# A change to a kernel

A Trainium2 kernel in Tile. Each change is traced through the code before it is run; then its result is given, and at the end why.

## The inputs

From the reference program:

~~~python
D_MODEL = 2048
BATCH = 1
SEQ = 256
DEPTH = 2
N_A = DEPTH // 2
N_B = DEPTH - N_A
EPS = 1e-6
D_FF = 4 * D_MODEL
GLA_HEADS = 4
GLA_DK = (D_MODEL // 2) // GLA_HEADS
GLA_DV = D_MODEL // GLA_HEADS
GLA_GATE_RANK = 16
GLA_GATE_TAU = 16.0
GLA_CHUNK = 64
GLA_QK = GLA_HEADS * GLA_DK
GLA_VV = GLA_HEADS * GLA_DV
GLA_IN = 2 * GLA_QK + 2 * GLA_VV + GLA_GATE_RANK
SWA_HEAD_DIM = 64
SWA_Q_HEADS = D_MODEL // SWA_HEAD_DIM
SWA_KV_HEADS = SWA_Q_HEADS // 8
SWA_GROUP = SWA_Q_HEADS // SWA_KV_HEADS
SWA_WINDOW = 128
SWA_BLOCK = 128
kernel_name = "yoco_gla_swa_sink_hybrid"
_drawn_inputs = setup_inputs
def setup_inputs(seed: int = 0) -> dict:
    key = jax.random.key(seed)
    ks = jax.random.split(key, 20)
    n = jax.random.normal
    f = jnp.float32
    D = D_MODEL
    kvw = SWA_KV_HEADS * SWA_HEAD_DIM
    return {
        "x": n(ks[0], (BATCH, SEQ, D), f),
        "norm_mix": 1.0 + 0.02 * n(ks[1], (DEPTH, D), f),
        "norm_mlp": 1.0 + 0.02 * n(ks[2], (DEPTH, D), f),
        "mlp_w1": n(ks[3], (DEPTH, D, D_FF), f) * D ** -0.5,
        "mlp_w2": n(ks[4], (DEPTH, D_FF, D), f) * D_FF ** -0.5,
        "a_w_in": n(ks[5], (N_A, D, GLA_IN), f) * D ** -0.5,
        "a_w_g2": n(ks[6], (N_A, GLA_GATE_RANK, GLA_QK), f) * GLA_GATE_RANK ** -0.5,
        "a_b_g": 0.1 * n(ks[7], (N_A, GLA_QK), f),
        "a_g_o": 1.0 + 0.02 * n(ks[8], (N_A, GLA_DV), f),
        "a_w_o": n(ks[9], (N_A, GLA_VV, D), f) * GLA_VV ** -0.5,
        "kv_norm": 1.0 + 0.02 * n(ks[10], (D,), f),
        "kv_w_k": n(ks[11], (D, kvw), f) * D ** -0.5,
        "kv_w_v": n(ks[12], (D, kvw), f) * D ** -0.5,
        "kv_g_k": 1.0 + 0.02 * n(ks[13], (SWA_HEAD_DIM,), f),
        "b_w_q": n(ks[14], (N_B, D, SWA_Q_HEADS * SWA_HEAD_DIM), f) * D ** -0.5,
        "b_g_q": 1.0 + 0.02 * n(ks[15], (N_B, SWA_HEAD_DIM), f),
        "b_sinks": 0.5 * n(ks[16], (N_B, SWA_Q_HEADS), f),
        "b_w_o": n(ks[17], (N_B, SWA_Q_HEADS * SWA_HEAD_DIM, D), f) * D ** -0.5,
    }
def setup_inputs(seed=0):
    import zlib
    import numpy as np
    out = dict(_drawn_inputs(seed))
    spreads = {}
    factors = {'a_g_o': 5.132, 'kv_norm': 8.0, 'kv_g_k': 8.0, 'b_g_q': 8.0, 'b_sinks': 34.54}
    for name, (base, spread) in spreads.items():
        noise = np.random.default_rng([zlib.crc32(name.encode()), seed]).standard_normal(out[name].shape)
        drawn = base * np.exp(spread * noise) if base else spread * noise
        out[name] = __import__('jax').numpy.asarray(drawn.astype(out[name].dtype))
    for name, factor in factors.items():
        out[name] = (out[name] * factor).astype(out[name].dtype)
    return out
~~~

## The kernel

This version passes the check below. Parts that the changes do not touch are left out, as marked.

~~~python
from contextlib import ExitStack
import concourse.bass as bass
import concourse.tile as tile
from concourse import mybir
from concourse.masks import make_identity
from concourse._compat import with_exitstack
F32 = mybir.dt.float32
F32R = mybir.dt.float32r
I32 = mybir.dt.int32
AF = mybir.ActivationFunctionType
ALU = mybir.AluOpType
AX = mybir.AxisListType
PSUM = bass.MemoryType.PSUM
P = 128
T = 256
NT = T // P
D = 2048
KT = D // P
C = 512
NC4 = D // C
EPS = 1e-6
H = 4
DK = 256
DV = 512
RANK = 16
TAU = 16.0
GLR0 = 6144
LEVELS = (64, 32, 16, 8, 4, 2, 1)
HD = 64
NEG = -1.0e30
WS = 3
WHL = 4
WPRI = 60
QPRI = 100
LV = 2
WARM = 11
CS = 13
RS = 4
MX = 2
# ... lines 40 to 45 stand in the diff
def yoco_kernel(ctx: ExitStack, tc: tile.TileContext, x, norms, mlp_w1, mlp_w2, a_w_in, w_glr, w_gate, a_g_o, a_w_o,
                kv_w_k, kv_w_v, kv_g_k, b_w_q, b_g_q, b_sinks, b_w_o, out):
    nc = tc.nc
    const = ctx.enter_context(tc.tile_pool(name="const", bufs=1))
    xp = ctx.enter_context(tc.tile_pool(name="xp", bufs=NC4))
    actp = ctx.enter_context(tc.tile_pool(name="actp", bufs=8))
    wp = ctx.enter_context(tc.tile_pool(name="wp", bufs=2))
    sm = ctx.enter_context(tc.tile_pool(name="sm", bufs=2))
    ps = {tag: ctx.enter_context(tc.tile_pool(name=f"ps_{tag}", bufs=n, space=PSUM))
          for tag, n in (("tp", 2), ("ms", 2), ("acc", 4))}
    def bank(shape, tag, dtype=F32):
        return ps[tag].tile(shape, dtype, name=tag, tag=tag)
    def small():
        return bank([P, C], "ms")
    due, now = {}, [0]
    def later(n, fn):
        due.setdefault(now[0] + n, []).append(fn)
    def tick():
        now[0] += 1
        for fn in due.pop(now[0], ()):
            fn()
    def mm(o, l, r, start=True, stop=True, **kw):
        nc.tensor.matmul(o, lhsT=l, rhs=r, start=start, stop=stop, **kw)
    ident = const.tile([P, P], F32, name="ident")
    make_identity(nc, ident)
    identr = const.tile([P, P], F32R, name="identr")
    nc.vector.tensor_copy(out=identr, in_=ident)
    ones = const.tile([P, P], F32, name="ones")
    nc.gpsimd.memset(ones, 1.0)
    gT = const.tile([P, 5 * KT], F32, name="gT")
    dmas = []
    with tc.high_priority(offset=WPRI):
        dmas.append(nc.scalar.dma_start(out=gT, in_=norms))
    G_MIX0, G_MIX1, G_MLP0, G_MLP1, G_KV = (gT[:, KT * i:KT * (i + 1)] for i in range(5))
    idle = bank([P, P], "ms")
    for _ in range(WARM):
        mm(idle, ones, ones)
    warm = const.tile([P, 1], F32, name="warm")
    mhalf = const.tile([P, 8], F32, name="mhalf")
    nc.gpsimd.memset(mhalf, -0.5)
    def halve(ws, o=C, n=2):
        whs = [wp.tile([P, 2, C], F32R, name="wh", tag="wh", bufs=WHL) for _ in range(2)]
        wl = wp.tile([P, 4, C], F32R, name="wl", tag="wl", bufs=WS)
        with tc.high_priority(offset=WPRI):
            for k in range(0, 4, n):
                wh = whs[k // 2]
                js, ks = slice(k % 2, k % 2 + n), slice(k, k + n)
                w = ws[k // 2] if isinstance(ws, list) else ws[:, ks, :o]
                nc.scalar.copy(out=wh[:, js, :o], in_=w)
                nc.vector.tensor_sub(out=wl[:, ks, :o], in0=w, in1=wh.bitcast(F32)[:, js, :o])
        return [(whs[k // 2][:, k % 2], wl[:, k]) for k in range(4)]
    def split_w(parts, step=4):
        ws = wp.tile([P, 4, C], F32, name="ws", tag="ws", bufs=WS)
        with tc.high_priority(offset=WPRI):
# ... lines 100 to 110 left out
    def gemm_mov(src, act, evac, step=4):
        accs = []
        def run(kq):
            if kq == 0:
                accs.extend(bank([P, C], "acc") for _ in range(NT))
            halves = split_w(src(kq), step)
            ah, al, _ = act[kq]
            for k in range(4):
                wh, wl = halves[k]
                for t in reversed(range(NT)):
                    tt = slice(t * P, (t + 1) * P)
                    st, sp = kq == 0 and k == 0, kq == 3 and k == 3
                    mm(accs[t], ah[:, k, tt], wh, st, False, skip_group_check=True)
                    mm(accs[t], ah[:, k, tt], wl, False, False, skip_group_check=True)
                    mm(accs[t], al[:, k, tt], wh, False, sp, skip_group_check=True)
                if k == 1:
                    tick()
            tick()
            if kq == 3:
                for t in reversed(range(NT)):
                    evac(t, accs[t])
        return run
    def gemm_sta(src, act, evac, widths=(P, P, P, P), first=None):
        nf = len(widths)
        accs = []
        def run(kq):
            if kq == 0:
                accs.extend(bank([P, 2, T], "acc") for _ in range((nf + 1) // 2))
            halves = first(kq, src(kq)[0]) if first else split_w(src(kq))
            ah, al, _ = act[kq]
            for k in range(4):
                wh, wl = halves[k]
                order = [(u, f) for f in range(nf) for u in (0, 2, 1)]
                if first and kq == k == 0:
                    order = [(u, f) for u in range(3) for f in range(nf)]
                for u, f in order:
                    w, a = ((wh, ah), (wh, al), (wl, ah))[u]
                    mm(accs[f // 2][:widths[f], f % 2, :], w[:, f * P:f * P + widths[f]], a[:, k],
                       kq == k == u == f % 2 == 0, kq == k == 3 and u == 1, skip_group_check=True)
                if k == 1:
                    tick()
            tick()
            if kq == 3:
                for b, acc in enumerate(accs):
                    evac(b, acc)
        return run
    wide_tags = [("acc",) * 4, ("tp", "ms", "tp", "ms")]
    def gemm_wide(src, act, evac):
# ... lines 159 to 161 left out
        def run(kq):
            if kq == 0:
                accs.extend(bank([P, 2, T], tag) for tag in tags)
            halves = split_w(src(kq))
            ah, _, a = act[kq]
            order = [(k, f) for k in range(4) for f in range(4)]
            if kq == 0:
                order = [(k, 2 * h + f) for h in range(2) for k in range(4) for f in range(2)]
            for i, (k, f) in enumerate(order):
                wh, wl = (w[:, f * P:(f + 1) * P] for w in halves[k])
                mm(accs[f].rearrange("p u t -> p (u t)"), wh, a[:, k].rearrange("p u t -> p (u t)"),
                   kq == 0 and k == 0, False, skip_group_check=True)
                mm(accs[f][:, 1], wl, ah[:, k], False, kq == 3 and k == 3, skip_group_check=True)
                if i == 7:
                    tick()
            tick()
            if kq == 3:
                for f in range(4):
                    evac(f, accs[f])
        return run
    class Seven:
        def __init__(self, block, act, es, wx, wy=None):
            self.at, self.act, self.wx, self.banks = block, act, wx, {}
            self.es, self.wy = es, wy
        def block(self, i, j):
            return self.at(i, j).rearrange("(k p) n -> p k n", p=P)
        def use(self, b):
            if b in self.banks:
                return self.banks[b], False
            self.banks[b] = bank([P, C], "tp" if b == "D" else "acc")
            return self.banks[b], True
        def load(self, i, j, ws=None):
            if ws is None:
                ws = wp.tile([P, 4, C], F32, name="ws", tag="ws", bufs=WS)
# ... lines 196 to 198 left out
        def load_x(self, i, j, more=True):
            with tc.high_priority(offset=WPRI):
                for n in range(2):
                    o, a = self.wx[n], self.block(i, j)[:, 2 * n:2 * n + 2]
                    if more:
# ... lines 204 to 233 left out
        def run(self, after, order="1 21 3 7 31 e 5 20 30 6 2 4"):
            self.late = "a" in order
            for step in order.split():
                if step == "a":
                    after["a"](self.banks["A"])
                elif len(step) == 2:
                    i, j = int(step[0]), int(step[1])
                    self.plain(i, j, *("EF" if j else "AC"))
                else:
                    (self.ef if step == "e" else getattr(self, "p" + step))(after)
        def p1(self, after):
# ... lines 245 to 247 left out
            after["p1"](p)
# ... lines 249 to 251 left out
        def p7(self, after):
            b12 = self.load(0, 1)
            with tc.high_priority(offset=WPRI):
                nc.vector.tensor_add(out=b12, in0=b12, in1=self.y)
            after["p7"](self.product("C", self.op(3), b12))
        def ef(self, after):
            after["ef"](self.banks["E"], self.banks["F"])
        def p5(self, after):
            p = self.product("D", self.op(0), self.wx)
            self.load_x(1, 1)
            after["p5"](p)
        def p6(self, after):
            after["p56"](self.product("D", self.op(1), self.wx))
        def p2(self, after):
# ... lines 266 to 272 left out
        def p4(self, after):
            after["c"](self.product("C", self.token(1, 1), self.wx))
    def go_all(run):
        for kq in range(4):
            run(kq)
# ... lines 278 to 280 left out
    def scaled(act, kt, src, gcol):
        ah, al, _ = act
        h = nc.scalar.activation(out=ah[:, kt], in_=src, func=AF.Copy, scale=gcol)
        l = nc.vector.scalar_tensor_tensor(out=al[:, kt], in0=src, scalar=gcol, in1=ah.bitcast(F32)[:, kt],
# ... lines 285 to 289 left out
    def along(rb, r):
        pt = small()
# ... lines 292 to 295 left out
        nc.scalar.copy(out=rb, in_=pt[:, :T])
# ... lines 297 to 303 left out
    def first_piece(c, ap):
        act0.append(new_act())
        ws = wp.tile([P, 4, C], F32, name="ws", tag="ws", bufs=WS)
        whs = [wp.tile([P, 2, C], F32R, name="wh", tag="wh", bufs=WHL) for _ in range(2)]
        wl = wp.tile([P, 4, C], F32R, name="wl", tag="wl", bufs=WS)
# ... lines 309 to 324 left out
        def cast(k):
            with behind(last):
                wh = whs[k // 2][:, k % 2]
                h = nc.scalar.copy(out=wh, in_=ws[:, k])
# ... lines 329 to 339 left out
        else:
# ... lines 341 to 349 left out
            with behind([tail[nc.scalar]]):
                last[:] = [nc.scalar.copy(out=warm, in_=ones[:, 0:1])]
        with tc.high_priority(offset=WPRI):
# ... lines 353 to 359 left out
    gp = ga.enter_context(tc.tile_pool(name="gp", bufs=1))
# ... lines 361 to 364 left out
    def square_x(c):
        if c % 2 == 0:
            sqx.append(actp.tile([P, 2, 4, T], F32, name="sqx", tag="act"))
        nc.scalar.activation(out=sqx[c // 2][:, c % 2], in_=xt[c], func=AF.Square)
# ... lines 369 to 374 left out
    def norm_x():
        pt = small()
# ... lines 377 to 380 left out
    def rstd_x():
        for c in range(NC4):
            later(2 + c // 2, lambda c=c: square_x(c))
        later(5, sum_x)
        later(9, norm_x)
        later(10, lambda: along(rb, rstd))
        later(10, lambda: nc.scalar.mul(out=rbq, in_=rb, mul=DK ** -0.5))
    g2 = ga.enter_context(tc.tile_pool(name="g2", bufs=2))
# ... lines 389 to 409 left out
    def load_gate():
        wg = g2.tile([P, 1024], F32, name="wg", tag="mlev")
        nc.gpsimd.dma_start(out=wg, in_=w_gate)
        nc.scalar.copy(out=wgh, in_=wg)
        nc.vector.tensor_sub(out=wgl, in0=wg, in1=wgh.bitcast(F32))
    def glr(acc, n):
        ws = wp.tile([P, KT, P], F32, name="ws", tag="ws", bufs=WS)
        with tc.high_priority(offset=WPRI):
            nc.sync.dma_start(out=ws, in_=w_glr.rearrange("(k p) n -> p k n", p=P))
        for j in range(2):
            js = slice(8 * j, 8 * j + 8)
            wh = wp.tile([P, 8, P], F32R, name="wh", tag="wh", bufs=WHL)
            with tc.high_priority(offset=WPRI):
                nc.scalar.copy(out=wh, in_=ws[:, js])
# ... lines 424 to 430 left out
        def evac():
            z = g2.tile([P, T], F32, name="z", tag="og")
            nc.scalar.copy(out=z, in_=acc[:, 1])
# ... lines 434 to 436 left out
            nc.scalar.copy(out=zin, in_=z)
            nc.vector.tensor_sub(out=zin[32:64], in0=z[32:64], in1=zin.bitcast(F32)[32:64])
        later(n, evac)
# ... lines 440 to 456 left out
    def cumsum(c2):
# ... lines 458 to 461 left out
        nc.scalar.copy(out=two(bT[c2 // 2], c2 % 2), in_=bp)
# ... lines 463 to 468 left out
    def level(s, hp):
# ... lines 470 to 483 left out
        later(LV, lambda: level_gram(s, hp, m))
# ... lines 485 to 505 left out
    def cross(hp):
# ... lines 507 to 514 left out
        def gram():
# ... lines 516 to 519 left out
            nc.scalar.copy(out=AT[:, 2, 2 * hp:2 * hp + 2], in_=gp_)
        later(LV, gram)
    w_in = a_w_in[0]
    def gemm_k(c, first=None):
        def evac_k(b, acc):
            def scale():
                nc.vector.tensor_mul(out=two(kTt[c], b), in0=acc.rearrange("p c (t n) -> p c t n", t=NT), in1=rb4)
            later(9 if c == 0 else 1, scale)
# ... lines 528 to 532 left out
    def levels(hp, n):
        later(4, lambda: diag(hp))
        for i, s in enumerate(LEVELS):
            later(n + 2 * i, lambda s=s: level(s, hp))
        later(n + 2 * len(LEVELS), lambda: cross(hp))
    run = gemm_k(0, first=first_piece)
    for c in range(NC4):
        if c == NC4 - 1:
            rstd_x()
        run(c)
    later(3, load_gate)
    glr(bank([P, 2, T], "tp"), 5)
    for hh in range(2):
        for t in range(NT):
            later(6 + 4 * hh + 2 * t, lambda t=t, hh=hh: gate(t, hh))
    for c2 in range(4):
        later(CS + c2, lambda c2=c2: cumsum(c2))
# ... lines 550 to 555 left out
    def mix(h, t, act):
# ... lines 557 to 562 left out
        junk = sm.tile([P, C], F32, name="junk", tag="junk", bufs=1)
        ov = sm.tile([P, 2], F32, name="ov", tag="ov")
        nc.scalar.activation(out=junk, in_=op, func=AF.Square, accum_out=ov[:, 0:1])
# ... lines 566 to 570 left out
        nc.scalar.copy(out=oh, in_=og)
        nc.vector.tensor_sub(out=ol, in0=og, in1=oh.bitcast(F32))
        def flip():
            tt = slice(0, P) if t == 0 else slice(T - 1, P - 1, -1)
            for src, dst in ((oh, act[0]), (ol, act[1])):
                tp = bank([P, 4, P], "tp", F32R)
                for k in range(4):
                    nc.tensor.transpose(out=tp[:, k, :], in_=src[:, k * P:(k + 1) * P], identity=identr)
                nc.scalar.copy(out=dst[:, :, tt], in_=tp.bitcast(F32))
        later(MX + (h > 1), flip)
    def combinations(os, bs, us, es, sf):
        ua, ub = us
        sub = lambda o, i, j: nc.vector.tensor_sub(out=o, in0=i, in1=j)
        sub(es[:, 0], ua[:, :, P:], ub[:, :, P:])
        sub(es[:, 1], ua[:, :, :P], es[:, 0])
        sub(sf[:, 0], ub[:, :, :P], es[:, 1])
        sub(sf[:, 1], ua[:, :, :P], ua[:, :, P:])
        for o, e in zip(os, (es[:, 0], es[:, 1], sf[:, 0], sf[:, 1])):
            nc.scalar.copy(out=o[:, 0, bs], in_=e)
            sub(o[:, 1, bs], e, o.bitcast(F32)[:, 0, bs])
    xh, comb = {}, {}
    def normed(b, *cs):
        bs = slice(2 * b, 2 * b + 2)
        us = []
        for c in cs:
# ... lines 596 to 602 left out
            ah, al, _ = xh[c]
            nc.scalar.copy(out=ah[:, bs], in_=u)
            nc.vector.tensor_sub(out=al[:, bs], in0=u, in1=ah.bitcast(F32)[:, bs])
            us.append(u)
# ... lines 607 to 613 left out
        combinations(comb["es"], bs, us, *(g2.tile([P, 2, 2, P], F32, name="xe", tag="ol") for _ in range(2)))
    def seven_vr(h):
        wx = [wx0, g2.tile([P, 2, C], F32, name="wx1", tag="mlev")]
        z = Seven(lambda i, j: w_in[i * C:(i + 1) * C, (2048, 4096)[j] + h * C:][:, :C], xh, comb["es"], wx)
        add = lambda o, i, j: nc.vector.tensor_add(out=o, in0=i, in1=j)
        sub = lambda o, i, j: nc.vector.tensor_sub(out=o, in0=i, in1=j)
        v = g2.tile([P, C], F32, name="vp", tag="vp", bufs=1)
        for t in range(NT):
            vs[h, t] = g2.tile([P, DV], F32, name="v", tag="v", bufs=4)
            gs[h, t] = g2.tile([P, DV], F32, name="g", tag="g", bufs=4)
        x11, x21, x12, x22 = vs[h, 0], vs[h, 1], gs[h, 0], gs[h, 1]
# ... lines 625 to 627 left out
        ef = []
        def p56(p):
            add(v, p, v)
            add(x12, ef[0], v)
            silu(x12)
            sub(x22, v, x22)
            add(x22, ef[1], x22)
            silu(x22)
            sub(x21, x21, v)
        z.run({"p1": lambda p: nc.scalar.mul(out=v, in_=p, mul=-1.0), "p7": lambda p: nc.scalar.copy(out=x22, in_=p),
               "ef": lambda e, f: ef.extend((e, f)), "p5": lambda p: nc.scalar.copy(out=x21, in_=p), "p56": p56,
               "a": lambda p: nc.scalar.copy(out=x11, in_=p), "c": lambda p: add(x21, p, x21)},
# ... lines 640 to 645 left out
    for h in range(H):
        def evac_v(t, acc, h=h):
            v = g2.tile([P, DV], F32, name="v", tag="v", bufs=4)
            nc.scalar.activation(out=v, in_=acc, func=AF.Copy, scale=rstd[:, t:t + 1])
            vs[h, t] = v
        def evac_r(t, acc, h=h):
            g = g2.tile([P, DV], F32, name="g", tag="g", bufs=4)
# ... lines 653 to 655 left out
        if h < 2:
            if h == 2 - 1:
                for n, fn in ((6, (0, 0, 1)), (8, (1, 0, 1)), (11, (0, 2)), (12, (1, 2)), (13, (0, 3)), (14, (1, 3))):
                    later(n, lambda fn=fn: normed(*fn))
# ... lines 660 to 663 left out
        for t in range(NT):
            later(2 + t, lambda h=h, t=t: mix_head(h, t))
    xs = [None] * NC4
    def turn_x(c):
        tps = [bank([P, 4, P], "tp") for _ in range(NT)]
        for t in range(NT):
            src = xt[c][:, :, :P]
            if t:
                src = g2.tile([P, 4, P], F32, name="xr", tag="og")
                nc.scalar.copy(out=src, in_=xt[c][:, :, T - 1:P - 1:-1])
# ... lines 674 to 676 left out
        for t in range(NT):
            nc.scalar.copy(out=xs[c][:, t], in_=tps[t].rearrange("p k n -> p (k n)"))
    def back(c, b):
        tp = bank([P, 2, NT, P], "tp")
        for j in range(2):
            for t in range(NT):
                nc.tensor.transpose(out=tp[:, j, t], in_=xs[c][:, t, (2 * b + j) * P:(2 * b + j + 1) * P],
                                    identity=ident)
        return tp.rearrange("p j t n -> p j (t n)")
    def operands(acts, gains, c, b):
        tp = back(c, b)
        for a, g in zip(acts, gains):
            if b == 0:
                a[c] = new_act()
            for j in range(2):
                kt = 2 * b + j
                scaled(a[c], kt, tp[:, j], g[:, c * 4 + kt:c * 4 + kt + 1])
    def add_to(c, acts, gains, sq, r, last=NC4 - 1):
        def evac(t, acc):
# ... lines 696 to 698 left out
            junk = sm.tile([P, C], F32, name="junk", tag="junk", bufs=1)
            nc.scalar.activation(out=junk, in_=xs[c][:, t], func=AF.Square, accum_out=sq[:, t, c:c + 1])
            if t == 0:
                for b in range(2):
                    later(1 + b, lambda b=b: operands(acts, gains, c, b))
                if c == last:
                    later(1, lambda: rstd_of(r, sq))
# ... lines 706 to 712 left out
    def residual(w, act, gains, first=False, room=None):
        sq, r = new_norm()
        acts = [{} for _ in gains]
        evacs = [add_to(c, acts, gains, sq, r, 2 if room else 3) for c in range(NC4)]
        runs = [gemm_mov(piece(w, c * C), act, evacs[c]) for c in range(NC4)]
        if first:
            for c in range(2):
                later(1 + 2 * c, lambda c=c: turn_x(c))
# ... lines 721 to 723 left out
        if first:
            for c in (2, 3):
                later(c, lambda c=c: turn_x(c))
        es = []
        if room:
            for b in range(2):
                later(COMB[b], lambda b=b: combine_act(es, act, b, room))
# ... lines 731 to 736 left out
        v, wx = room["v"](), room["wx"]()
        x11, x21, x12, x22 = (xs[c][:, t] for c in (2, 3) for t in range(NT))
        add = lambda o, p: nc.vector.tensor_add(out=o, in0=p, in1=o)
        sub = lambda o, p: nc.vector.tensor_sub(out=o, in0=o, in1=p)
        def p56(p):
# ... lines 742 to 744 left out
            sub(x21, v)
# ... lines 746 to 749 left out
        zs.run({"p1": lambda p: nc.scalar.mul(out=v, in_=p, mul=-1.0), "p7": lambda p: sub(x22, p),
                "ef": lambda e, f: (add(x12, e), add(x22, f)), "p5": lambda p: add(x21, p), "p56": p56,
# ... lines 752 to 754 left out
    def combine_act(es, act, b, room):
        bs = slice(2 * b, 2 * b + 2)
        if not es:
            pair = actp.tile([P, 2, 2, 4, P], F32R, name="cmb", tag="act")
            es.extend([pair[:, i] for i in range(2)] + room["es"]())
        us = []
        for c in range(2):
            u = room["u"]()
            nc.vector.tensor_add(out=u, in0=act[c][0].bitcast(F32)[:, bs], in1=act[c][1].bitcast(F32)[:, bs])
            us.append(u)
        combinations(es, bs, us, *(room["e"]() for _ in range(2)))
    (actm,), rm = residual(a_w_o[0], acto, (G_MLP0,), True, {
        "v": lambda: g2.tile([P, C], F32, name="vp", tag="vp", bufs=1),
        "wx": lambda: [wx0, g2.tile([P, 2, C], F32, name="wx1", tag="mlev")],
        "es": lambda: [g2.tile([P, 2, 4, P], F32R, name="cmb1", tag="mlev"),
                       wgh.rearrange("p (a k n) -> p a k n", a=2, k=4)],
        "u": lambda: g2.tile([P, 2, T], F32, name="xu", tag="oh"),
        "e": lambda: g2.tile([P, 2, 2, P], F32, name="xe", tag="ol")})
    ga.close()
    def mlp(w1, w2, act, r, gains):
        mx = ExitStack()
        mp = mx.enter_context(tc.tile_pool(name="mp", bufs=2))
        rb = sm.tile([P, T], F32, name="rb", tag="rb")
        later(RS + 2, lambda: along(rb, r))
        rb2 = twice(rb)
        sq, nr = new_norm() if gains else (None, None)
        acts = [{} for _ in gains]
        wide_tags.sort()
        vs = [mp.tile([P, C], F32, name=f"v{n}", bufs=1) for n in range(2)]
        dp = mx.enter_context(tc.tile_pool(name="dp", bufs=1, space=bass.MemoryType.DRAM))
        kept = [dp.tile([P, 2, 2, 4, P], F32, name=f"kept{i}") for i in range(2)]
        room = {"u": lambda: mp.tile([P, 2, T], F32, name="m", tag="m"),
                "e": lambda: mp.tile([P, 2, 2, P], F32, name="e", tag="e")}
        def new_sums():
            pairs = [actp.tile([P, 2, 2, 4, P], F32R, name="cmb", tag="act") for _ in range(2)]
            return pairs, [a[:, i] for a in pairs for i in range(2)]
        def form_sums(pairs, es, b):
            combine_act(es, act, b, room)
            if b:
                for a, o in zip(pairs, kept):
                    nc.sync.dma_start(out=o, in_=a.bitcast(F32))
        def fetch_sums(pairs):
            for a, o in zip(pairs, kept):
                with tc.high_priority(offset=WPRI):
                    nc.gpsimd.dma_start(out=a.bitcast(F32), in_=o)
        def two_columns(col, es, hs, put):
            x = mp.tile([P, 4, C], F32, name="wx", tag="wx")
            add = lambda o, i, j: nc.vector.tensor_add(out=o, in0=i, in1=j)
            sub = lambda o, i, j: nc.vector.tensor_sub(out=o, in0=i, in1=j)
            h, ef = {}, []
            def relu(o, i, t):
                nc.scalar.activation(out=o, in_=i, func=AF.Relu, scale=r[:, t:t + 1])
            def turn(j, t, h):
                tp = bank([P, 4, P], "tp")
                for k in range(4):
# ... lines 810 to 821 stand in the diff
                relu(x12, x12, 0)
                later(1, lambda: turn(1, 0, x12))
                sub(x22, v, x22)
                add(x22, ef[1], x22)
                relu(x22, x22, 1)
                later(2, lambda: turn(1, 1, x22))
                sub(x21, x21, v)
            def p2(p):
                relu(h["v"], p, 0)
                later(1, lambda: turn(0, 0, h["v"]))
            def p4(p):
                add(h["21"], p, h["21"])
                relu(h["21"], h["21"], 1)
                later(1, lambda: turn(0, 1, h["21"]))
# ... lines 836 to 857 stand in the diff
                mm(pt[:, i:i + 1], ident, ones[:, 0:1])
        def new_ops():
            pairs = [actp.tile([P, 2, 2, 4, P], F32R, name="ops", tag="act") for _ in range(2)]
            return [t[:, i] for t in pairs for i in range(2)] + \
                [mp.tile([P, 2, 4, P], F32R, name=f"op{i}", bufs=1) for i in range(3)]
        def combine(op, odd, uf):
            ua, ub = uf[0], uf.get(1)
            def half(i, a):
                nc.scalar.copy(out=op[i][:, 0], in_=a)
                nc.vector.tensor_sub(out=op[i][:, 1], in0=a, in1=op[i].bitcast(F32)[:, 0])
            def less(a, b):
                e = mp.tile([P, 4, P], F32, name="e", tag="e")
                nc.vector.tensor_sub(out=e, in0=a, in1=b)
                return e
            if not odd:
                half(0, ua[:, :, :P])
                half(6, less(ua[:, :, :P], ua[:, :, P:]))
                return
            e = less(ua[:, :, P:], ub[:, :, P:])
            s = less(ua[:, :, :P], e)
            half(4, e)
            half(2, less(ub[:, :, :P], s))
            half(5, s)
            half(1, ub[:, :, :P])
            half(3, ub[:, :, P:])
        def seven(w, n, op, us, g, acts, gains, sq, nr):
            c0, c1 = 2 * n, 2 * n + 1
            x11, x21, x12, x22 = (xs[c][:, t] for c in (c0, c1) for t in range(NT))
            v = vs[n]
            def block(i, j):
                return w[i * C:(i + 1) * C, (c0 + j) * C:(c0 + j + 1) * C]
            def load(pool, tag, bufs, i, j):
                ws = pool.tile([P, 4, C], F32, name=tag, tag=tag, bufs=bufs)
                with tc.high_priority(offset=WPRI):
                    nc.sync.dma_start(out=ws, in_=block(i, j).rearrange("(k p) n -> p k n", p=P))
                return ws
            def more(ws, i, j):
                with tc.high_priority(offset=WPRI):
                    nc.gpsimd.dma_start(out=ws, in_=block(i, j).rearrange("(k p) n -> p k n", p=P), accum_op=ALU.add)
            banks = {}
            def use(b):
                if b in banks:
                    return banks[b], False
                banks[b] = bank([P, C], "ms" if b in "EF" else "acc")
                return banks[b], True
            def product(b, o, ws):
                p, st = use(b)
                halves = halve(ws)
                for k in range(4):
                    wh, wl = halves[k]
                    mm(p, op[o][:, 0, k], wh, st and k == 0, False, skip_group_check=True)
# ... lines 909 to 912 left out
            def plain(i, j, b0, b1, apart=False):
                halves = split_w([block(i, j)])
                ah, al, _ = us[i]
                ps_ = [use(b) for b in (b0, b1)]
                order = [(k, t) for k in range(4) for t in range(NT)]
                for n, (k, t) in enumerate(sorted(order, key=lambda kt: kt[1]) if apart else order):
                    wh, wl = halves[k]
                    p, st = ps_[t]
                    tt = slice(t * P, (t + 1) * P)
                    mm(p, ah[:, k, tt], wh, st and k == 0, False, skip_group_check=True)
                    mm(p, ah[:, k, tt], wl, False, False, skip_group_check=True)
                    mm(p, al[:, k, tt], wh, False, k == 3, skip_group_check=True)
# ... lines 925 to 927 left out
            sub = lambda o, p: nc.vector.tensor_sub(out=o, in0=o, in1=p)
            def send(c, t, b=0, k=4, queue=nc.scalar if n == 0 else nc.sync):
                if c not in left:
                    left[c] = mp.tile([P, 4, T], F32, name="xt", tag="u")
                tp = bank([P, 4, P], ("tp", "ms")[t * n])
                for j in range(k):
                    nc.tensor.transpose(out=tp[:, j, :], in_=xs[c][:, t, (b + j) * P:(b + j + 1) * P], identity=ident)
                o, r, tt = left[c][:, b:b + k, t * P:(t + 1) * P], c * C + b * P, slice(t * P, (t + 1) * P)
                nc.scalar.copy(out=o, in_=tp[:, :k])
                queue.dma_start(out=out[r:r + k * P, tt].rearrange("(k p) t -> p k t", p=P), in_=o)
            def done(c):
                if not gains:
                    for t in range(NT):
                        later(2 + t, lambda t=t: send(c, t))
                    return
                for t in range(NT):
                    junk = sm.tile([P, C], F32, name="junk", tag="junk", bufs=1)
                    nc.scalar.activation(out=junk, in_=xs[c][:, t], func=AF.Square, accum_out=sq[:, t, c:c + 1])
                turn.append(c)
                for b in range(2):
                    later(2 + b if n else 4 + b if c == c1 else 9 + 2 * b, lambda b=b: operands(acts, gains, c, b))
                if len(turn) == NC4:
                    later(1, lambda: rstd_of(nr, sq))
            x = load(mp, "wx", 2, 0, 0)
            p = product("A", 0, x)
            more(x, 0, 1)
            if g == 0:
                nc.scalar.mul(out=v, in_=p, mul=-1.0)
            else:
                sub(v, p)
            plain(2, 1, "E", "F")
            y = load(mp, "wy", 1, 1, 1)
            product("E", 2, y)
            plain(3, 1, "E", "F")
            add(x12, banks["E"])
            add(x22, banks["F"])
            b12 = load(wp, "ws", WS, 0, 1)
            with tc.high_priority(offset=WPRI):
                nc.vector.tensor_add(out=y, in0=y, in1=b12)
            p = product("D", 4, x)
            more(x, 1, 1)
            add(x21, p)
            sub(x22, product("C", 6, y))
            for i in (2, 3):
                plain(i, 0, "A", "C", i == 2)
            add(v, product("D", 5, x))
            if g == 3:
                add(x12, v)
                add(x22, v)
                done(c1)
                sub(x21, v)
            b21 = load(wp, "ws", WS, 1, 0)
            with tc.high_priority(offset=WPRI):
                nc.vector.tensor_add(out=x, in0=x, in1=b21)
            product("A", 1, b21)
            add(x11, banks["A"])
            if g == n + 2 == 3 and not gains:
                p, _ = use("C")
                halves = halve(x)
                for b in range(2):
                    bs = slice(b * T, (b + 1) * T)
                    for k in range(4):
                        wh, wl = (w[:, bs] for w in halves[k])
                        mm(p[:, bs], op[3][:, 0, k], wh, False, False, skip_group_check=True)
                        mm(p[:, bs], op[3][:, 0, k], wl, False, False, skip_group_check=True)
                        mm(p[:, bs], op[3][:, 1, k], wh, False, k == 3, skip_group_check=True)
                    tick()
                    add(x21[:, bs], p[:, bs])
                send(c0, 0)
                for b in range(2):
                    send(c0, 1, 2 * b, 2, nc.scalar if b else nc.sync)
                return
            add(x21, product("C", 3, x))
            if g == 3:
                done(c0)
        turn, left = [], {}
        for g in range(4):
            w = w2[g * D:(g + 1) * D]
            us, op, uf = {}, None, {}
            op = new_ops()
            sums, es = new_sums()
            if g:
                fetch_sums(sums)
                for c in range(2):
                    uf[c] = mp.tile([P, 4, T], F32, name="u", tag="u")
                def put_uf(c, tt, tp, uf=uf):
# ... lines 1014 to 1020 stand in the diff
                later(RS + 3, lambda: pause(2))
                for c in range(2):
                    ms = {}
                    def evac_u(f, acc, c=c, ms=ms, uf=uf, op=op):
                        if f % 2 == 0:
                            ms[0] = mp.tile([P, 2, T], F32, name="m", tag="m")
                        if f == 0:
                            uf[c] = mp.tile([P, 4, T], F32, name="u", tag="u")
                        m, j = ms[0], f % 2
                        nc.scalar.copy(out=m[:, j], in_=acc[:, 1])
                        nc.vector.tensor_add(out=m[:, j], in0=acc[:, 0], in1=m[:, j])
                        if j == 0:
                            return
                        bs = slice(f - 1, f + 1)
                        nc.vector.scalar_tensor_tensor(out=m, in0=m, scalar=0.0, in1=rb2, op0=ALU.max, op1=ALU.mult)
                        nc.scalar.activation(out=uf[c][:, bs], in_=m, func=AF.Square)
                        if f == 3:
                            combine(op, c, uf)
                    go_all(gemm_wide(piece(w1, c * C), act, evac_u))
            def put_us(j, tt, tp, us=us):
                c = 3 - j
# ... lines 1042 to 1051 stand in the diff
        mx.close()
        return acts, nr
    (actk, actq), rstd = mlp(mlp_w1[0], mlp_w2[0], actm, rm, (G_KV, G_MIX1))
    sa = ExitStack()
    sp = sa.enter_context(tc.tile_pool(name="sp", bufs=1))
    s2 = sa.enter_context(tc.tile_pool(name="s2", bufs=2))
    own = sp.tile([P, P], F32, name="own")
    nc.gpsimd.memset(own, 1.0)
    nc.gpsimd.affine_select(out=own, in_=own, compare_op=ALU.is_ge, fill=0.0, base=0, pattern=[[-1, P]],
                            channel_multiplier=1)
    bias0 = sp.tile([P, P], F32, name="bias0")
    nc.gpsimd.memset(bias0, 0.0)
    nc.gpsimd.affine_select(out=bias0, in_=bias0, compare_op=ALU.is_ge, fill=NEG, base=0, pattern=[[-1, P]],
                            channel_multiplier=1)
    ownT = sp.tile([P, P], F32, name="ownT")
    nc.gpsimd.memset(ownT, 1.0)
    nc.gpsimd.affine_select(out=ownT, in_=ownT, compare_op=ALU.is_ge, fill=0.0, base=0, pattern=[[1, P]],
                            channel_multiplier=-1)
    prevT = sp.tile([P, P], F32, name="prevT")
    nc.gpsimd.tensor_sub(out=prevT, in0=ones, in1=ownT)
    nsink = sp.tile([P, 32], F32, name="nsink")
    nc.gpsimd.dma_start(out=nsink, in_=b_sinks.broadcast_to([P, 32]))
    nc.gpsimd.tensor_scalar(out=nsink, in0=nsink, scalar1=-1.0, scalar2=None, op0=ALU.mult)
    gk = sp.tile([P, 2, HD], F32, name="gk")
    nc.gpsimd.dma_start(out=gk[:, 0], in_=kv_g_k.rearrange("(o n) -> o n", o=1).broadcast_to([P, HD]))
    nc.gpsimd.dma_start(out=gk[:, 1], in_=b_g_q.broadcast_to([P, HD]))
    gkq = sp.tile([P, 1, HD], F32, name="gkq")
    later(4, lambda: nc.vector.scalar_tensor_tensor(out=gkq[:, 0], in0=gk[:, 0], scalar=HD ** -0.5, in1=gk[:, 1],
                                                    op0=ALU.mult, op1=ALU.mult))
    def rows(m, n):
        return m.rearrange("p (o n) -> p o n", o=1).broadcast_to([P, n, P])
    kh = sp.tile([P, 4, NT, P], F32R, name="kh")
    kl = sp.tile([P, 4, NT, P], F32R, name="kl")
    vv = sp.tile([P, NT, 4, HD], F32, name="vv")
    def head_norm(acc, n, t):
        sq = s2.tile([P, n, HD], F32, name="hsq", tag="hsq")
        nc.scalar.activation(out=sq, in_=acc, func=AF.Square, scale=rstd[:, t:t + 1])
        hv = s2.tile([P, 2, 8], F32, name="hv", tag="hv")
        nc.vector.tensor_reduce(out=hv[:, 0, :n], in_=sq, axis=AX.X, op=ALU.add)
        rsqrt(hv[:, 1, :n], hv[:, 0, :n], hv[:, 0, :n], 1.0 / HD, n)
        return hv[:, 1, :n]
    def flip(src, n, dst):
        for i in range(0, n, 4):
            tp = bank([P, 4, P], "tp", F32R)
            for j in range(4):
                nc.tensor.transpose(out=tp[:, j, :], in_=src(i + j), identity=identr)
            nc.scalar.copy(out=dst(i), in_=tp.bitcast(F32))
    def evac_kv(t, acc):
        a = acc.rearrange("p (h d) -> p h d", d=HD)
        rq = head_norm(a[:, 0:4], 4, t)
        rq = rq.rearrange("p (n o) -> p n o", o=1).broadcast_to([P, 4, HD])
        kn = s2.tile([P, 4, 1, HD], F32, name="kn", tag="kn")
# ... lines 1104 to 1109 left out
        nc.scalar.copy(out=khl[:, 0], in_=kn2)
        nc.vector.tensor_sub(out=khl[:, 1], in0=kn2, in1=khl.bitcast(F32)[:, 0])
        later(5 + t, lambda: flip(lambda i: khl[:, i // 4, i % 4].rearrange("p a d -> p (a d)"), 8,
# ... lines 1113 to 1116 left out
    def evac_q2(g):
        def evac(t, acc):
            a = acc.rearrange("p (h d) -> p h d", d=HD)
            qhl = s2.tile([P, 8, 2, HD], F32R, name="qhl", tag="qhl")
            with tc.high_priority(offset=QPRI):
                nc.scalar.copy(out=qhl[:, :, 0], in_=a)
# ... lines 1123 to 1126 left out
            later(SQ[t], lambda: flip(lambda i: qhl[:, i].rearrange("p a d -> p (a d)"), 8, lambda i: q[:, i:i + 4]))
            qTs[g, t] = q, f
        return evac
    def scores(g, t, sc):
        q = qTs[g, t][0]
        n = 4 if t == 0 else 2
        for i in range(0, 8, n):
# ... lines 1134 to 1141 left out
            else:
                nc.scalar.copy(out=d, in_=pt[:, :, 0])
# ... lines 1144 to 1160 left out
        with tc.high_priority(offset=QPRI):
# ... lines 1162 to 1164 left out
    def masked(t, sc):
        scp = sc.rearrange("p (a f) n -> p f a n", f=2)
        pos = []
        for f in range(2):
            tp = bank([P, 4, P], "tp")
            for p in range(4):
                nc.tensor.transpose(out=tp[:, p, :], in_=scp[:, f, p], identity=ident)
            po = s2.tile([P, 4, P], F32, name="po", tag="po")
            if t == 0:
                nc.scalar.copy(out=po, in_=tp)
                pos.append(((po, 0),))
            else:
                pv = s2.tile([P, 4, P], F32, name="pv", tag="pv")
                for o, m in ((po, ownT), (pv, prevT)):
                    nc.vector.tensor_mul(out=o, in0=tp, in1=rows(m, 4))
                pos.append(((po, 1), (pv, 0)))
        return pos
    def weighted(g, t, pos):
        if acta[g] is None:
            acta[g] = new_act()
        ah, al, _ = acta[g]
# ... lines 1186 to 1189 left out
        tt = slice(t * P, (t + 1) * P)
        nc.scalar.copy(out=ah[:, :, tt], in_=ops)
        nc.vector.tensor_sub(out=al[:, :, tt], in0=ops, in1=ah.bitcast(F32)[:, :, tt])
    def attend(g):
# ... lines 1194 to 1200 left out
        for t in range(NT):
            steps = (lambda t=t: a(t), lambda t=t: divide(sc[t], sums[t]), lambda t=t: b(t),
                     lambda t=t: weighted(g, t, pos[t]))
            for n, step in zip(ATT, steps):
                later(n[t], step)
# ... lines 1206 to 1208 left out
    (actm,), rm = residual(b_w_o[0], acta, (G_MLP1,), False, {
        "v": lambda: s2.tile([P, C], F32, name="vp", tag="hsq"),
        "wx": lambda: [s2.tile([P, 2, C], F32, name="wx", tag="sc") for _ in range(2)],
        "es": lambda: [s2.tile([P, 2, 4, P], F32R, name="cmb1", tag="qTt") for _ in range(2)],
# ... lines 1213 to 1232 left out
def kernel(**inputs):
# ... lines 1234 to 1240 left out
    for name, a in _layout(inputs).items():
        arrays[f"in_{name}_dram"] = a
        args.append(nc.dram_tensor(f"in_{name}_dram", a.shape, _mybir.dt.from_np(a.dtype), kind="ExternalInput").ap())
    for i, (shape, dtype) in enumerate(_OUTS):
        dt = _mybir.dt.from_np(_np.dtype(dtype))
        args.append(nc.dram_tensor(f"out_{i}_dram", shape, dt, kind="ExternalOutput").ap())
# ... lines 1247 to 1250 left out
~~~

## The check

Each version is built for the chip and then run in the instruction-level simulator with its race detector on. The run must end, and the outputs must be finite and agree with the reference within bounds. A version can fail by a data race, a semaphore race, a deadlock, NaN or inf, wrong values, a read of memory that it has not written, or a refusal by the build. The simulator fills memory that was never written with NaN and refuses most reads of bytes that still belong to an earlier tile. Tile gives a tile its slot at its first write; tiles of one tag take their slots in the order in which the code first writes them, while other ready work may be reordered; a deadlock over slots is found when the kernel is built.

## Change 1, to the kernel above

~~~diff
--- before.py
+++ after.py
@@ -40,6 +40,7 @@
 COMB = (1, 3)
 ORDERS = "1 21 3 7 31 e 5 20 30 6 2 4", "21 1 31 3 7 e 5 20 30 6 2 4"
 KEEP = 5, 7
+OPS = 7, 9
 SQ = (3, 2)
 ATT = (5, 3), (9, 6), (10, 8), (11, 10)
 @with_exitstack
@@ -810,12 +811,16 @@
                     nc.tensor.transpose(out=tp[:, k, :], in_=h[:, k * P:(k + 1) * P], identity=ident)
                 put(j, slice(t * P, (t + 1) * P), tp)
             def p1(p):
-                h["v"], h["22"] = hs()
+                h["v"] = hs("v")
                 nc.scalar.mul(out=h["v"], in_=p, mul=-1.0)
+            def p7(p):
+                h["22"] = hs("22")
+                nc.scalar.copy(out=h["22"], in_=p)
             def p5(p):
-                h["21"], h["12"] = hs()
+                h["21"] = hs("21")
                 nc.scalar.copy(out=h["21"], in_=p)
             def p56(p):
+                h["12"] = hs("12")
                 v, x21, x12, x22 = (h[i] for i in ("v", "21", "12", "22"))
                 add(v, p, v)
                 add(x12, ef[0], v)
@@ -836,22 +841,14 @@
             z = Seven(lambda i, j: w1[i * C:(i + 1) * C, col[j]:col[j] + C], act, es,
                       [x[:, 2 * i:2 * i + 2] for i in range(2)],
                       lambda: mp.tile([P, 4, C], F32, name="wy", tag="wy", bufs=1))
-            z.run({"p1": p1, "p7": lambda p: nc.scalar.copy(out=h["22"], in_=p),
-                   "ef": lambda e, f: ef.extend((e, f)), "p5": p5, "p56": p56, "a": p2, "c": p4}, "1 21 3 31 5 7 20 e 6 2 30 a 4")
+            z.run({"p1": p1, "p7": p7, "ef": lambda e, f: ef.extend((e, f)), "p5": p5, "p56": p56, "a": p2, "c": p4},
+                  "1 21 3 7 5 31 20 e 6 2 30 a 4")
         def h_ops():
-            n = iter(range(2))
-            def more():
-                h = mp.tile([P, 2, C], F32, name="h", tag=f"op{next(n)}", bufs=1)
-                return h[:, 0], h[:, 1]
-            return more
+            hs = [mp.tile([P, 2, C], F32, name="h", tag=f"op{i}", bufs=1) for i in range(2)]
+            at = {"v": (0, 0), "22": (0, 1), "21": (1, 0), "12": (1, 1)}
+            return lambda n: hs[at[n][0]][:, at[n][1]]
         def h_rest():
-            n = iter(range(2))
-            def more():
-                if next(n) == 0:
-                    return tuple(mp.tile([P, C], F32, name="h", tag="m") for _ in range(2))
-                h = mp.tile([P, 2, C], F32, name="h", tag="u")
-                return h[:, 0], h[:, 1]
-            return more
+            return lambda n: mp.tile([P, C], F32, name="h", tag={"21": "e", "12": "u"}.get(n, "m"))
         def pause(n):
             pt = small()
             for i in range(n):
@@ -1014,7 +1011,7 @@
                     nc.scalar.activation(out=uf[c][:, :, tt], in_=tp, func=AF.Square)
                 two_columns([g * D + c * C for c in range(2)], es, h_ops(), put_uf)
                 for odd in range(2):
-                    later(3 + odd, lambda odd=odd, op=op, uf=uf: combine(op, odd, uf))
+                    later(OPS[odd], lambda odd=odd, op=op, uf=uf: combine(op, odd, uf))
             else:
                 for b in range(2):
                     later(KEEP[b], lambda b=b, sums=sums, es=es: form_sums(sums, es, b))
@@ -1042,10 +1039,9 @@
                 if c not in us:
                     us[c] = new_act()
                 ah, al, _ = us[c]
-                u = mp.tile([P, 4, P], F32, name="e", tag="e")
                 nc.scalar.activation(out=ah[:, :, tt], in_=tp, func=AF.Square)
-                nc.scalar.activation(out=u, in_=tp, func=AF.Square)
-                nc.vector.tensor_sub(out=al[:, :, tt], in0=u, in1=ah.bitcast(F32)[:, :, tt])
+                nc.scalar.activation(out=tp, in_=tp, func=AF.Square)
+                nc.vector.tensor_sub(out=al[:, :, tt], in0=tp, in1=ah.bitcast(F32)[:, :, tt])
             two_columns([g * D + c * C for c in (3, 2)], es, h_rest(), put_us)
             for n in range(2):
                 seven(w, n, op, us, g, acts, gains, sq, nr)
~~~

### Trace

1. Hunks in diff order.
 - `OPS = 7, 9` is a new constant.
 - `p1` takes only "v", a new `p7` takes "22", `p5` takes "21", and `p56` takes "12".
 - `z.run` gets the order "1 21 3 7 5 31 20 e 6 2 30 a 4" in place of "1 21 3 31 5 7 20 e 6 2 30 a 4".
 - `h_ops` makes two [P,2,C] tiles on tags op0 and op1, with v/22 in op0 and 21/12 in op1.
 - `h_rest` makes four [P,C] tiles: v and 22 on tag "m", 21 on tag "e", 12 on tag "u". All three tags sit in `mp`, bufs=2.
 - `combine` for g>0 moves from `later(3 + odd)` to `later(OPS[odd])`.
 - `put_us` drops its "e" tile and squares `tp` in place in PSUM.

2. Names in the callbacks. `p7` stores `h["22"]` at step 7, which precedes step 6, where `p56` reads it. "21" is stored at step 5 and "12" at the start of `p56`, and its first access is the write `add(x12, ef[0], v)`. `ef` is extended at step "e", before step 6. Every byte has a writer before its reader. `p2` overwrites `h["v"]` after `p56` has read it, so it carries a WAR on `add(x12, ef[0], v)`.

3. Is the in-place square legal? `nc.scalar.activation(out=tp, in_=tp, ...)` writes 4-byte data into PSUM from ScalarE, which the Trainium skill's PSUM page allows. The following `tensor_sub` has one PSUM input (`tp`) and one SBUF input (`ah`), within the limit of one PSUM tensor. `ah` is written from `tp` before the overwrite, and both are ScalarE accesses of a tracked tile. This closes.

4. Are `h_ops` slots safe? op0 and op1 have bufs=1. h on op0 is first written in `p1`, and `op[4]`, `op[5]` only in `combine(op, 1, uf)` via `half(4, e)` and `half(5, s)`. The h tiles finish with `turn` one tick after `p4`, and combine now comes at 7 or 9 ticks. The even combine touches `op[0]` and `op[6]` only. No overlap arises here.

5. Tick counts. `Seven.product` and its `plain` are left out. The sibling `product` in `seven` has four lines missing after its first `mm`, which must hold two more `mm` and a return of p. That leaves room for one tick. The sibling `plain` has three lines missing, one of which must define `add`, so an `if` and a `tick()` remain, giving two ticks at most natural reading. This matches `gemm_mov`: one tick per 12 matmuls. Taking 1 per product and 2 per plain, from the registration of combine at tick 0, the second `two_columns` (the `us` one) runs:
 - 1: tick 1
 - 21: ticks 2, 3
 - 3: tick 4
 - 7: tick 5
 - 5: tick 6, then `p5` first-writes "21"
 - 31: ticks 7, 8
 - 20: ticks 9, 10
 - 6: tick 11, then `p56`
 - 2: tick 12
 - 30: ticks 13, 14
 - 4: tick 15

 So combine(0) is emitted at tick 7 and combine(1) at tick 9. Both are before `seven` reads `op`, so that read is good. All `put_uf` turns are traced by tick 1, so the reads of `uf` follow their writes.

6. Tag "m" in the g>0 pass: v and 22 take the two slots. Combine uses no "m". In g=0, `evac_u` and `form_sums` use "m" before the second `two_columns`. This closes.

7. Tag "e", two slots, g=1. "21" takes slot 0 at tick 6. It is needed by `sub(x21, x21, v)`, then by `p4`'s add and relu, then by `turn(0, 1, h["21"])` after tick 15. Does combine fit in the other slot?
 - Tick 7, even: `less(ua[:, :, :P], ua[:, :, P:])` takes slot 1, `half(6, ...)` reads it, and it is freed.
 - Tick 9, odd: `e = less(ua[:, :, P:], ub[:, :, P:])` takes slot 1. Then `s = less(ua[:, :, :P], e)` writes a new "e" tile while reading e. Slot 1 cannot be released before s is written, and slot 0 belongs to "21". So s must wait for the last transpose of "21".

 With the old 3 and 4, the combines were traced before any such tile, and h tiles did not use "e".

8. Can "21" finish without s? Tag "u" has two slots, held by `uf[0]` and `uf[1]`. `uf[0]` is read by s's own write. `uf[1]` is read by `half(2, less(ub[:, :, :P], s))`, which needs s. Neither is released. The new "12" is tag "u", third in order, so `add(x12, ef[0], v)` waits for s.
 - `turn(1, 0, x12)` then waits. Its `tp` bank is first written by a transpose of x12.
 - `turn(0, 1, h["21"])` takes a later `tp` tile. Tiles of one tag are first written in code order, so its transposes cannot start before those of x12.
 - `relu(h["v"], p, 0)` in `p2` also waits, since x12's add has not read v, and `turn(0, 0, h["v"])` with its earlier `tp` tile stands behind it.

 Cycle: s waits for "21" to be released; "21" waits for its turn; that turn waits for the x12 turn's bank; x12 waits for a "u" slot; the "u" slot waits for s. Reordering other ready work does not break it.

9. Does g=0 meet it? There `combine` runs inside `evac_u`, at the end of each `gemm_wide`, before the second `two_columns`. `form_sums` at 5 and 7 falls within the first eight-tick `gemm_wide`. So g=0 is free of it and g=1 is the first case.

10. How firm is the tick count? The fault needs only that `p5` is traced before combine(1) at tick 9. With one tick per product it is, by three ticks. Only two ticks per product would put tick 9 inside step 5, before the write of "21". The line gap in the sibling speaks against that.

11. Weighing. The callbacks, PSUM square, op0/op1 and "m" close. The odd combine needs two live "e" slots while "21" holds one, and the release of "21" stands behind "12", which needs a "u" slot that the same combine holds. The slot cycle should be found at build time. The left-out tick lines in `Seven` are the remaining doubt. Forecast: deadlock.

Verdict before the run: it deadlocks (chance of passing: 12 in 100).

### Result

The version deadlocked.

~~~text
DeadlockException: Deadlock detected!
Tile wy_6153 (needed by I-6154, InstDMACopy from kernel.py::889) is waiting for a slot of tag 'wy' (without tag= or offset=, a tile's tag is its name) of pool 'mp' (bufs=1); all of that tag's slots are held by wy_5863.
Tile e_5639 (needed by I-5640, InstTensorTensor from kernel.py::867) is waiting for a slot of tag 'e' (without tag= or offset=, a tile's tag is its name) of pool 'mp' (bufs=2); all of that tag's slots are held by e_5637, h_5575.
Tile h_5684 (needed by I-5686, InstTensorTensor from kernel.py::803) is waiting for a slot of tag 'u' of pool 'mp' (bufs=2); all of that tag's slots are held by u_5118, u_5119.
Tile wx_6397 (needed by I-6398, InstDMACopy from kernel.py::207) is waiting for a slot of tag 'wx' (without tag= or offset=, a tile's tag is its name) of pool 'mp' (bufs=2); all of that tag's slots are held by wx_5796, wx_6094.
Tile wh_5886 (needed by I-5889, InstTensorCopy from kernel.py::95) is waiting for a slot of tag 'wh' (without tag= or offset=, a tile's tag is its name) of pool 'wp' (bufs=4); all of that tag's slots are held by wh_5830, wh_5831, wh_5865, wh_5866.
Tile ws_6051 (needed by I-6052, InstDMACopy from kernel.py::889) is waiting for a slot of tag 'ws' (without tag= or offset=, a tile's tag is its name) of pool 'wp' (bufs=3); all of that tag's slots are held by ws_5884, ws_5965, ws_5998.
If the tiles on a line above must be live at the same time, raise bufs= for their tag or give some of them another tag.
  line 1243, in kernel: with _tile.TileContext(nc) as tc:
~~~

## Trying a fix

Steps 7 and 8 found it: `e_5639` is `s`, refused by `e_5637` and `h_5575` ("21"); `h_5684` is "12", refused by `u_5118` and `u_5119`. The tag choice in `h_rest` is at fault. "21", live across `combine`, must hold no "e" slot; exchanging its tag with "12" needs no space.

~~~diff
--- before.py
+++ after.py
@@ -849,5 +849,5 @@
             return lambda n: hs[at[n][0]][:, at[n][1]]
         def h_rest():
-            return lambda n: mp.tile([P, C], F32, name="h", tag={"21": "e", "12": "u"}.get(n, "m"))
+            return lambda n: mp.tile([P, C], F32, name="h", tag={"21": "u", "12": "e"}.get(n, "m"))
         def pause(n):
             pt = small()
~~~

"21" may wait in `p5` for the "u" slot of `uf[0]`, but the odd `combine` frees it using both "e" slots and no PSUM or later h tile. "12" takes "e" only in `p56`, likely traced at tick 11, after `OPS[1]`. Tile sizes and counts stay equal. The new risk is a wait through the D bank held by `p5`; the earlier turns come before it, so a pass is likely, unless left-out lines hide another fault. Chance of passing: 82 in 100.

The patched version passed the check.

The run confirms that exchanging the two tags in `h_rest` cures the fault; the patched version was not run on a chip. The delayed combines and the other hunks stay. Given up is an overlap: the copy in `p5`, and with it the next use of bank D, waits until the odd combine has read `uf[0]`. In the cause, "must hold no "e" slot" is too strong: by the code, a third "e" slot would also break this cycle, given the space. No other printed place needs mending.

## Why change 1 failed

The deciding rules are that a tile gets its slot at its first write and that tiles of one tag are first written in code order; both come from the check's text. A tile whose first write reads another tile of its own tag therefore needs two slots at once.

Before the change, `h_rest` used only "m" and "u", and the combines came at ticks 3 and 4, so no `h` tile stood in "e" and both `uf` tiles were read without waiting for one.

On a chip. The build stops while the instructions are being ordered, so no program exists and nothing reaches a chip.

The trace in hindsight. Steps 7 and 8 decided it. The ids in the message agree with the order that step 5 counted: "21" first, then the two combine tiles, then "12". Step 5 rested on left-out tick lines in `Seven`; the ids settle the doubt that step 10 kept open, whether "21" is written before the odd combine. The exact tick numbers stay unprinted. That g=1 is the first case (step 9) follows from the code, but the message does not name g. The pass of the patched version shows no second fault behind the first.

To carry over. When a change delays work or moves buffers to other pool tags, count per tag the tiles alive at the new point in code order, scratch included. Then follow what each holder's last reader waits for, through the first-write order of other tags such as the PSUM transpose banks.
